# A change to a kernel

A Trainium2 kernel in Tile for eight cores. Each change is traced through the code before it is run; then its result is given, and at the end why.

## The inputs

From the reference program:

~~~python
D_MODEL = 1024
BATCH = 1
SEQ = 2048
DEPTH = 1
HEAD_DIM = 64
D_ATTN = D_MODEL // 2
D_RWKV = D_MODEL - D_ATTN
N_Q_HEADS = D_ATTN // HEAD_DIM
N_KV_HEADS = max(1, N_Q_HEADS // 4)
Q_PER_KV = N_Q_HEADS // N_KV_HEADS
D_KV = N_KV_HEADS * HEAD_DIM
WINDOW = 128
BLOCK = 128
N_BUCKETS = 32
MAX_DISTANCE = 128
N_RWKV_HEADS = D_RWKV // HEAD_DIM
LORA_DECAY = 64
LORA_ICLR = 64
LORA_GATE = 128
RWKV_COLS = 3 * D_RWKV + LORA_DECAY + LORA_ICLR + LORA_GATE
RWKV_SPLITS = (D_RWKV, 2 * D_RWKV, 3 * D_RWKV, 3 * D_RWKV + LORA_DECAY, 3 * D_RWKV + LORA_DECAY + LORA_ICLR)
D_IN = D_ATTN + 2 * D_KV + RWKV_COLS
D_FF = 4 * D_MODEL
CONV_WIDTH = 3
NORM_EPS = 1e-6
GN_EPS = 64e-5
NEG_INF = -1e30
kernel_name = "hymba_swa_sink_rwkv7_convffn_sandwich"
_drawn_inputs = setup_float32
def setup_float32(seed: int = 0) -> dict:
    key = jax.random.key(0)
    ks = jax.random.split(key, 24)
    L = DEPTH
    nrm = lambda k, shape, s: jax.random.normal(k, shape, jnp.float32) * s
    return {
        "x": jax.random.normal(ks[0], (BATCH, SEQ, D_MODEL), jnp.float32),
        "norm_mix_pre": 1.0 + nrm(ks[1], (L, D_MODEL), 0.02),
        "norm_mix_post": 1.0 + nrm(ks[2], (L, D_MODEL), 0.02),
        "norm_ffn_pre": 1.0 + nrm(ks[3], (L, D_MODEL), 0.02),
        "norm_ffn_post": 1.0 + nrm(ks[4], (L, D_MODEL), 0.02),
        "w_in": nrm(ks[5], (L, D_MODEL, D_IN), D_MODEL ** -0.5),
        "rel_bias": nrm(ks[6], (N_BUCKETS, N_Q_HEADS), 0.5),
        "sinks": nrm(ks[7], (L, N_Q_HEADS), 0.5),
        "rwkv_shift_mix": jax.random.uniform(ks[8], (L, RWKV_COLS), jnp.float32),
        "w0": jax.random.uniform(ks[9], (L, D_RWKV), jnp.float32, -5.0, 0.0),
        "w_decay_up": nrm(ks[10], (L, LORA_DECAY, D_RWKV), 0.5 * LORA_DECAY ** -0.5),
        "a0": nrm(ks[11], (L, D_RWKV), 0.1),
        "w_iclr_up": nrm(ks[12], (L, LORA_ICLR, D_RWKV), 0.5 * LORA_ICLR ** -0.5),
        "w_gate_up": nrm(ks[13], (L, LORA_GATE, D_RWKV), LORA_GATE ** -0.5),
        "k_k": 0.85 + nrm(ks[14], (L, D_RWKV), 0.05),
        "k_a": 1.0 + nrm(ks[15], (L, D_RWKV), 0.05),
        "r_k": nrm(ks[16], (L, N_RWKV_HEADS, HEAD_DIM), 0.1),
        "ln_x_g": 1.0 + nrm(ks[17], (L, D_RWKV), 0.02),
        "ln_x_b": nrm(ks[18], (L, D_RWKV), 0.02),
        "w_out": nrm(ks[19], (L, D_MODEL, D_MODEL), D_MODEL ** -0.5),
        "w_ffn_up": nrm(ks[20], (L, D_MODEL, 2 * D_FF), D_MODEL ** -0.5),
        "conv_w": nrm(ks[21], (L, CONV_WIDTH, 2 * D_FF), CONV_WIDTH ** -0.5),
        "conv_b": nrm(ks[22], (L, 2 * D_FF), 0.02),
        "w_ffn_down": nrm(ks[23], (L, D_FF, D_MODEL), D_FF ** -0.5),
    }
def setup_float32(seed=0):
    import zlib
    import numpy as np
    out = dict(_drawn_inputs(seed))
    spreads = {}
    factors = {'norm_mix_post': 3.38,
     'norm_ffn_pre': 3.603,
     'norm_ffn_post': 17.528,
     'sinks': 43.048,
     'ln_x_g': 3.685,
     'ln_x_b': 3.771,
     'conv_b': 3.479}
    for name, (base, spread) in spreads.items():
        noise = np.random.default_rng([zlib.crc32(name.encode()), seed]).standard_normal(out[name].shape)
        drawn = base * np.exp(spread * noise) if base else spread * noise
        out[name] = __import__('jax').numpy.asarray(drawn.astype(out[name].dtype))
    for name, factor in factors.items():
        out[name] = (out[name] * factor).astype(out[name].dtype)
    return out
def setup_inputs():
    return {k: jnp.asarray(v).astype(jnp.bfloat16) for k, v in setup_float32(0).items()}
~~~

## The kernel

This version passes the check below. Parts that the changes do not touch are left out, as marked.

~~~python
import numpy as np
import concourse.bass as bass
import concourse.tile as tile
from concourse import mybir
BF = mybir.dt.bfloat16
F32 = mybir.dt.float32
AF = mybir.ActivationFunctionType
ALU = mybir.AluOpType
AX = mybir.AxisListType
GROUP = [list(range(8))]
KAPPA = float(np.exp(-0.5))
NEG = -1e30
def input_shard_spec():
    return {}
def _constants():
    ident = np.eye(128, dtype=np.float32)
    bones = np.kron(np.eye(2), np.ones((64, 64))).astype(np.float32)
    center = ident - bones / 64.0
    i = np.arange(64)
    strict_u = np.tile((i[:, None] < i[None, :]).astype(np.float32), (2, 1))
    incl_u = np.tile((i[:, None] <= i[None, :]).astype(np.float32), (2, 1))
    strict_l = np.tile((i[:, None] > i[None, :]).astype(np.float32), (2, 1))
    eye2 = np.tile(np.eye(64, dtype=np.float32), (2, 1))
# ... lines 24 to 29 left out
def _bucket_onehot():
    oh = np.zeros((33, 384), np.float32)
    for x in range(384):
        rel = 255 - x
        if 0 <= rel < 128:
            if rel < 16:
                b = rel
            else:
                v = np.float32(np.log(np.float32(rel) / np.float32(16))) / np.float32(np.log(8.0)) * np.float32(16)
                b = min(16 + int(v), 31)
            oh[b, x] = 1
        else:
            oh[32, x] = 1
    return oh
def kernel(tc, ins, outs):
    import ml_dtypes
# ... lines 46 to 50 left out
    oh_dram = nc.inline_tensor(bf(_bucket_onehot()), name="c_onehot")
# ... lines 52 to 55 left out
    scratch = nc.dram_tensor("bias_scratch", (128 * 3072 + 3072,), BF)
    pid = nc.partition_id()
    W = lambda n: ins[n][0]
    x_all = ins["x"][0]
    from contextlib import ExitStack
    with ExitStack() as top:
        P = top.enter_context
        per = P(tc.tile_pool(name="per", bufs=1))
        ring = P(tc.tile_pool(name="ring", bufs=2))
        psum = P(tc.tile_pool(name="psum", bufs=5, space=bass.MemoryType.PSUM))
        uid = [0]
        def T(pool, shape, dt, name):
            return pool.tile(shape, dt, name=name, tag=name)
        acts = []
        loaded = [None]
        order = mybir.DependencyInfo(mybir.DependencyClass.NoSync, mybir.DependencyReason.DATA)
        def table(name):
            pl = nc.scalar.preload_act_table_set(name)
            for a in acts:
                tc.add_manual_dep(pl.ins, a.ins.name, order, reason="table set")
            acts.clear()
            loaded[0] = pl
        def act_fn(o_, i_, func, **kw):
            a = nc.scalar.activation(o_, i_, func, **kw)
            tc.add_manual_dep(a.ins, loaded[0].ins.name, order, reason="table set")
            acts.append(a)
        def PS(shape, dt=F32):
            uid[0] += 1
            return psum.tile(shape, dt, name="ps%d" % uid[0], tag="ps")
        def PA(shape, dt=F32):
            uid[0] += 1
            return psum.tile(shape, dt, name="pa%d" % uid[0], tag="pa", bufs=3)
        cst = T(per, [128, consts_np.shape[1]], BF, "cst")
        o = 0
        sl = {}
# ... lines 91 to 93 left out
        ident = sl["ident"]
        par = T(per, [128, 64], F32, "par")
# ... lines 96 to 98 left out
        x2 = T(per, [128, 2, 1024], BF, "x2")
        gpost = T(per, [128, 1024], BF, "gpost")
        gpost2 = T(per, [128, 1024], BF, "gpost2")
# ... lines 102 to 104 left out
        mx = mixctx.enter_context(tc.tile_pool(name="mx", bufs=1))
        mx2 = mixctx.enter_context(tc.tile_pool(name="mx2", bufs=2))
        s1ctx = ExitStack()
        s1 = s1ctx.enter_context(tc.tile_pool(name="s1", bufs=1))
        x_halo = s1.tile([128, 1024], BF, name="x_halo", tag="tC")
# ... lines 110 to 118 left out
        for n, k in (("rwkv_shift_mix", 14), ("w0", 4), ("a0", 4), ("k_k", 4), ("k_a", 4), ("r_k", 4), ("ln_x_g", 4), ("ln_x_b", 4), ("norm_mix_pre", 8), ("norm_ffn_pre", 8)):
            rows[n] = (r0, k)
            r0 += k
        def load_row(eng, n):
            r0, k = rows[n]
            src = ins[n][0]
            if n == "r_k":
                src = src.rearrange("(a b) d -> a (b d)", b=2)
            else:
                src = src.rearrange("(n p) -> n p", p=128)
            eng.dma_start(prow[r0:r0 + k, :], src)
# ... lines 130 to 132 left out
        for n in ("w0", "a0", "r_k", "ln_x_g", "ln_x_b", "norm_ffn_pre"):
            load_row(nc.gpsimd, n)
        rb = T(s1, [33, 8], BF, "rb")
        oh = T(s1, [33, 384], BF, "oh")
        nc.vector.memset(rb[32:33, :], NEG)
        nc.gpsimd.dma_start(rb[0:32, :], ins["rel_bias"][:, :])
        nc.gpsimd.dma_start(oh[:], oh_dram[:, :])
        w_rw = T(s1, [128, 8, 1792], BF, "w_rw")
        w_att = T(mx, [128, 8, 768], BF, "w_att")
        w_in_src = W("w_in").rearrange("(k p) n -> p k n", p=128)
        def load_w(c0, c1):
            nc.sync.dma_start(w_rw[:, :, c0:c1], w_in_src[:, :, 768 + c0:768 + c1])
        load_w(1536, 1792)
        wdp = T(s1, [128, 512], BF, "wdp")
        wap = T(s1, [128, 512], BF, "wap")
        wgp = T(s1, [128, 512], BF, "wgp")
        nc.vector.memset(wdp[64:128, :], 0.0)
        nc.vector.memset(wap[0:64, :], 0.0)
        nc.sync.dma_start(wdp[0:64, :], W("w_decay_up"))
        nc.sync.dma_start(wap[64:128, :], W("w_iclr_up"))
        for c0 in (512, 768, 0, 256, 1024):
            load_w(c0, c0 + (512 if c0 == 1024 else 256))
        nc.sync.dma_start(wgp[:], W("w_gate_up"))
        nc.sync.dma_start(w_att[:], w_in_src[:, :, 0:768])
        sinks = T(mx, [128, 8], BF, "sinks")
        nc.sync.dma_start(sinks[:], ins["sinks"].broadcast_to([128, 8]))
        crow = T(s1, [128, 2, 128], BF, "crow")
        cw = W("conv_w")
        for j in range(2):
# ... lines 162 to 164 left out
        nc.sync.dma_start(gpost[:], ins["norm_mix_post"].broadcast_to([128, 1024]))
        nc.sync.dma_start(gpost2[:], ins["norm_ffn_post"].broadcast_to([128, 1024]))
        rbb = s1.tile([33, 8, 128], BF, name="rbb", tag="tB")
        nc.gpsimd.tensor_copy(rbb[:], rb[:].unsqueeze(2).broadcast_to([33, 8, 128]))
        qz = T(mx, [128, 4, 2, 256], BF, "qz")
        nc.vector.memset(qz[64:128, :, 0, :], 0.0)
        nc.vector.memset(qz[0:64, :, 1, :], 0.0)
        seg16 = T(s1, [128, 16, 64], BF, "seg16")
# ... lines 173 to 178 left out
        def rsqrt_mean(pool, ss, scale, name, n=1):
            lg = pool.tile([128, n], F32, name=name + "l", tag="rsl")
            rs = pool.tile([128, n], F32, name=name + "r", tag="rsr")
            act_fn(lg[:], ss, AF.Ln, bias=epsn[:, 0:1], scale=scale)
            act_fn(rs[:], lg[:], AF.Exp, scale=-0.5)
            return rs
        MIX, W0, A0, KK, KA, RK, LG, LB, NM, NF = 0, 14, 18, 22, 26, 30, 34, 38, 42, 50
        hT = T(mx, [128, 8, 384], BF, "hT")
        def norm_t(src, dst, gain0, flag=None):
            junk = mx2.tile([128, 1024], BF, name="h", tag="h")
            ss = mx2.tile([128, 1], F32, name="ss", tag="ss")
            nc.scalar.activation(junk[:], src, AF.Square, accum_out=ss[:])
            rs = rsqrt_mean(mx2, ss[:], 1.0 / 1024, "n")
            dg = mx2.tile([128, 128], BF, name="dg", tag="dg")
            if flag is not None:
                nc.vector.tensor_scalar(dg[:], ident, rs[:], flag, ALU.mult, ALU.mult)
            else:
                nc.vector.tensor_scalar(dg[:], ident, rs[:], None, ALU.mult)
            for q in range(2):
                tp = PS([128, 4, 128])
                for k in range(4):
                    nc.tensor.matmul(tp[:, k, :], src[:, (q * 4 + k) * 128:(q * 4 + k + 1) * 128], dg[:], start=True, stop=True)
                g = par[:, gain0 + q * 4:gain0 + q * 4 + 4]
                nc.vector.tensor_tensor(dst[:, q * 4:q * 4 + 4], tp[:], g.unsqueeze(2).broadcast_to([128, 4, 128]), ALU.mult)
        pp = PA([128, 64], BF)
        nc.tensor.transpose(pp[:, 0:58], prow[:], ident[0:58, 0:58])
        nc.vector.tensor_copy(par[:, 0:58], pp[:, 0:58])
# ... lines 206 to 210 left out
        omm = T(s1, [128, 14], F32, "omm")
# ... lines 212 to 215 left out
        def shifted(m, dst):
            ps = PS([128, 257])
            for k in range(8):
                nc.tensor.matmul(ps[:], w_rw[:, k, m * 128:(m + 1) * 128], hT[:, k, 127:384], start=(k == 0), stop=(k == 7))
            tmp = mx2.tile([128, 256], F32, name="shtmp", tag="shtmp")
            nc.scalar.activation(tmp[:], ps[:, 1:257], AF.Identity, scale=omm[:, m:m + 1])
            nc.vector.scalar_tensor_tensor(dst, ps[:, 0:256], par[:, MIX + m:MIX + m + 1], tmp[:], ALU.mult, ALU.add)
        f2 = lambda t: t.rearrange("p a b -> p (a b)")
        v16 = lambda t: t[:].rearrange("p a (c b) -> p (a c) b", b=64)
        H = lambda hp: slice(hp * 64, hp * 64 + 64)
        L1 = T(s1, [128, 256], BF, "L1")
        L2 = T(s1, [128, 256], BF, "L2")
        kT = T(s1, [128, 4, 256], BF, "kT")
        rT = T(s1, [128, 4, 256], BF, "rT")
        vT = T(mx, [128, 4, 256], BF, "vT")
# ... lines 231 to 234 left out
        brep = s1.tile([128, 8, 384], BF, name="brep", tag="tA")
        for h in range(8):
            ps = PA([128, 384])
            nc.tensor.matmul(ps[:], rbb[:, h, :], oh[:], start=True, stop=True)
            if h % 2:
                nc.vector.tensor_copy(brep[:, h], ps[:])
            else:
                nc.scalar.copy(brep[:, h], ps[:])
        nc.gpsimd.dma_start(bass.AP(scratch, 0, [[3072, 128], [1, 3072]]), brep[:].rearrange("p h x -> p (h x)"))
        bias1 = T(mx, [128, 8, 256], BF, "bias1")
        nc.gpsimd.dma_start(bias1[:], bass.AP(scratch, 127, [[3071, 128], [384, 8], [1, 256]]))
        pcn = T(mx, [128, 128], BF, "pcn")
# ... lines 247 to 249 left out
        thw = T(s1, [128, 4, 256], F32, "thw")
        tha = T(s1, [128, 4, 256], BF, "tha")
        gate = T(mx, [128, 4, 256], BF, "gate")
# ... lines 253 to 261 left out
        cs = T(s1, [128, 1024], F32, "cs")
        nc.vector.tensor_tensor_scan(cs[:], f2(seg16[:]), f2(thw[:]), 0.0, ALU.mult, ALU.add)
        kkr = T(s1, [128, 4, 256], BF, "kkr")
        sqk = s1.tile([128, 4, 256], BF, name="sqk", tag="tB")
        rn = s1.tile([128, 4, 256], BF, name="rn", tag="tC")
# ... lines 267 to 279 left out
        PP = T(s1, [128, 16, 65], BF, "PP")
# ... lines 281 to 285 left out
        PT = T(mx, [128, 16], F32, "PT")
# ... lines 287 to 291 left out
        Bt = T(mx, [128, 16, 64], BF, "Bt")
        Kt = T(mx, [128, 16, 64], BF, "Kt")
        AR = T(mx, [128, 4, 2, 2, 128], BF, "AR")
# ... lines 295 to 308 left out
        for p in range(4):
            shifted(8 + p, vT[:, p])
        for q in range(2):
            ps = PS([128, 2, 256])
            for i in range(2):
                p = q * 2 + i
                nc.tensor.matmul(ps[:, i], wgp[:, p * 128:(p + 1) * 128], L2[:], start=True, stop=True)
            nc.scalar.copy(gate[:, q * 2:q * 2 + 2], ps[:])
# ... lines 317 to 327 left out
        XA = [T(mx, [128, 2, 4, 128], BF, "XA%d" % c) for c in range(2)]
        Btk = T(mx, [128, 2, 4, 128], BF, "Btk")
        Ktk = T(mx, [128, 2, 4, 128], BF, "Ktk")
        Vtk = T(mx, [128, 2, 4, 128], BF, "Vtk")
        akT = T(mx, [128, 2, 384], BF, "akT")
        avt = T(mx, [128, 3, 256], BF, "avt")
        G1 = T(mx, [128, 4, 256], BF, "G1")
        G2 = T(mx, [128, 4, 256], BF, "G2")
        def weave_proj():
            for j in range(4):
                ps = PA([128, 256])
# ... lines 339 to 355 left out
        def weave_attn():
            st = {}
            for b in range(2):
                mm = T(s2, [128, 8], F32, "mm%d" % b)
                nm = T(s2, [128, 8], F32, "nm%d" % b)
                sm = T(s2, [128, 8], F32, "sm%d" % b)
                Pm = T(s2, [128, 8, 256], BF, "Pm%d" % b)
                for j in range(4):
                    ps = PA([128, 2, 256])
                    for g in range(2):
                        nc.tensor.matmul(ps[:, g], qz[:, j, g, b * 128:(b + 1) * 128], akT[:, j // 2, b * 128:b * 128 + 256], start=True, stop=False)
                        nc.tensor.matmul(ps[:, g], ident, bias1[:, j * 2 + g, :], start=False, stop=(b == 1))
                        if b == 0:
                            nc.tensor.matmul(ps[:, g, 0:128], ident, pcn[:], start=False, stop=True)
                    nc.vector.tensor_reduce(mm[:, j * 2:j * 2 + 2], ps[:], AX.X, ALU.max)
                    skv = sinks[:, 2 * j:2 * j + 2]
                    nc.vector.tensor_tensor(mm[:, j * 2:j * 2 + 2], mm[:, j * 2:j * 2 + 2], skv, ALU.max)
                    nc.vector.tensor_scalar(nm[:, j * 2:j * 2 + 2], mm[:, j * 2:j * 2 + 2], -1.0, None, ALU.mult)
                    for g in range(2):
                        i = j * 2 + g
                        act_fn(Pm[:, i], ps[:, g], AF.Exp, bias=nm[:, i:i + 1], accum_out=sm[:, i:i + 1])
                    yield
                sk = T(s2, [128, 8], F32, "sk%d" % b)
                nc.vector.tensor_tensor(sk[:], nm[:], sinks[:], ALU.add)
                act_fn(sk[:], sk[:], AF.Exp)
                nc.vector.tensor_tensor(sm[:], sm[:], sk[:], ALU.add)
                nc.vector.reciprocal(sm[:], sm[:])
                for i in range(8):
                    nc.vector.tensor_scalar(Pm[:, i], Pm[:, i], sm[:, i:i + 1], None, ALU.mult)
                st[b] = Pm
                yield
            for b in range(2):
                Pm = st[b]
                for g in range(2):
                    tp = PA([128, 2, 4, 128], BF)
                    for kb in range(2):
                        for j in range(4):
                            nc.tensor.transpose(tp[:, kb, j, :], Pm[:, g * 4 + j, kb * 128:(kb + 1) * 128], ident)
                    ptb = mx2.tile([128, 2, 512], BF, name="ptb", tag="ptb")
                    nc.scalar.copy(ptb[:], tp[:].rearrange("p a b c -> p a (b c)"))
                    yield
                    ps = PA([128, 512])
                    for kb in range(2):
                        nc.tensor.matmul(ps[:], avt[:, b + kb, g * 128:(g + 1) * 128], ptb[:, kb], start=(kb == 0), stop=(kb == 1))
                    for hp in range(2):
                        nc.scalar.copy(attnT[H(hp), 2 * g:2 * g + 2, b * 128:(b + 1) * 128], ps[H(hp), :].rearrange("p (j h q) -> p j h q", j=2, h=2)[:, :, hp])
                    yield
        def weave_gate():
            for q in range(2):
                ps = PA([128, 512])
                nc.tensor.matmul(ps[:], sl["bones"], f2(rk[:, 2 * q:2 * q + 2]), start=True, stop=True)
                nc.vector.tensor_tensor(f2(G2[:, 2 * q:2 * q + 2]), ps[:], f2(vT[:, 2 * q:2 * q + 2]), ALU.mult)
                yield
            for p in range(4):
                nc.gpsimd.tensor_scalar(G2[:, p], G2[:, p], par[:, LB + p:LB + p + 1], None, ALU.add)
                nc.gpsimd.tensor_scalar(G1[:, p], gate[:, p], par[:, LG + p:LG + p + 1], None, ALU.mult)
            nc.gpsimd.tensor_tensor(G2[:], G2[:], gate[:], ALU.mult)
            yield
        wproj = weave_proj()
        def go(w, n=1):
            for _ in range(n):
                next(w, None)
        go(wproj, 4)
        for cj in range(2):
            def tr(src_of, dst):
                ps = PS([128, 4, 128], BF)
                for p in range(4):
                    nc.tensor.transpose(ps[:, p, :], src_of(p), ident)
                nc.scalar.copy(dst, ps[:])
            ch = lambda t: (lambda p: t[:, p * 4 + cj * 2:p * 4 + cj * 2 + 2, :].rearrange("q a b -> q (a b)"))
            tr(ch(Bt), Btk[:, cj])
            tr(ch(Kt), Ktk[:, cj])
            tr(lambda p: vT[:, p, cj * 128:(cj + 1) * 128], Vtk[:, cj])
            ps = PS([128, 4, 128], BF)
            for p in range(4):
                nc.tensor.transpose(ps[:, p, :], AR[:, p, cj, 0], ident)
            nc.vector.tensor_copy(XA[cj][:, :, :, 0:64].rearrange("q h p k -> q p h k"), ps[:].rearrange("q p (h k) -> q p h k", h=2))
        s1ctx.close()
        s2ctx = ExitStack()
        s2 = s2ctx.enter_context(tc.tile_pool(name="s2", bufs=1, reuse_waits="tile"))
        attnT = T(s2, [128, 4, 256], BF, "attnT")
        wattn = weave_attn()
# ... lines 438 to 450 left out
        for (cj, hp) in groups:
# ... lines 452 to 469 left out
            nc.vector.tensor_tensor(Ln_[g][:], lps[:], sl["sl"].unsqueeze(1).broadcast_to([128, 4, 64]), ALU.mult)
# ... lines 471 to 473 left out
            NT[g] = s2.tile([128, 4, 64], BF, name="NT%d%d" % g, tag="NT%d%d" % g, bufs=2)
            nc.vector.tensor_tensor(NT[g][:], LQb[g][:, :, 0:64], e4, ALU.add)
            cur[g] = (Ln_[g][:], LQb[g][:, :, 0:64])
        for it in range(6):
            for gi, g in enumerate(groups):
                cj, hp = g
                pn, pt = cur[g]
                if it < 5:
# ... lines 482 to 490 left out
                    pw = s2.tile([128, 4, 128], BF, name="pw%d%d" % g, tag="pw%d%d" % g, bufs=2)
# ... lines 492 to 497 left out
                if it > 0:
# ... lines 499 to 503 left out
                    nt = s2.tile([128, 4, 64], BF, name="NT%d%d" % g, tag="NT%d%d" % g, bufs=2)
# ... lines 505 to 513 left out
            go(wproj, 2)
            if it == 2:
                go(wgate, 3)
        go(wproj, 9)
# ... lines 518 to 529 left out
        U, QT = {}, {}
# ... lines 531 to 533 left out
        ARc = lambda c: AR[:, :, c // 2, 1, (c % 2) * 64:(c % 2) * 64 + 64]
        def unit_ops(c):
            cj, cp = c // 2, c % 2
            s = H(cp)
            qs = PS([128, 4, 128])
            for p in range(4):
                for hp in range(2):
                    g = (cj, hp)
                    h = H(hp)
                    Wm, Ym = WY[g][s, p, 0:64], WY[g][s, p, 64:128]
                    nc.tensor.matmul(qs[h, p, 0:64], Wm, LQb[g][s, p, 64:128], start=True, stop=True)
                    nc.tensor.matmul(qs[h, p, 64:128], Ym, LQb[g][s, p, 64:128], start=True, stop=False)
                    nc.tensor.matmul(qs[h, p, 64:128], Vtk[s, cj, p, h], LQk[g][s, p, 64:128], start=False, stop=True)
            if c == 0:
                nc.vector.tensor_tensor(Q2[:, :, 0:64], qs[:, :, 0:64], ARc(0), ALU.add)
            else:
                QT[c] = T(s2, [128, 4, 64], BF, "QT%d" % c)
                nc.vector.tensor_tensor(QT[c][:], qs[:, :, 0:64], ARc(c), ALU.add)
            nc.scalar.copy(Oloc[:, :, c * 64:(c + 1) * 64], qs[:, :, 64:128])
        def transition(c):
            cj, cp = c // 2, c % 2
            s = H(cp)
# ... lines 556 to 574 left out
            nc.scalar.copy(U[c][:, :, 64:128], ds[:, :, 64:128])
        def outputs(c, EZ):
            qs = PS([128, 4, 128])
            for p in range(4):
                for hp in range(2):
                    h = H(hp)
                    nc.tensor.matmul(qs[h, p, 0:64], EZ[h, p, 0:64], QT[c][h, p, :], start=True, stop=True)
                    nc.tensor.matmul(qs[h, p, 64:128], EZ[h, p, 64:128], QT[c][h, p, :], start=True, stop=True)
            nc.scalar.copy(Q2[:, :, c * 64:(c + 1) * 64], qs[:, :, 0:64])
            ol = Oloc[:, :, c * 64:(c + 1) * 64]
            nc.vector.tensor_tensor(ol, qs[:, :, 64:128], ol, ALU.add)
        EZs = {1: transition(0)}
        EZ = EZs[1]
# ... lines 588 to 591 left out
        for c in range(1, 4):
# ... lines 593 to 598 left out
            if c < 3:
                ez = T(s2, [128, 4, 128], BF, "EZ%d" % (c + 1))
                nc.vector.tensor_tensor(ez[:], es[:], PTv[:, :, c:c + 1].broadcast_to([128, 4, 128]), ALU.mult)
                EZ = EZs[c + 1] = ez
# ... lines 603 to 614 left out
        with tc.collective(replica_groups=GROUP, shared_outs=[every[:]], sems=1) as cc:
# ... lines 616 to 620 left out
            go(wattn, 20)
            cc.wait_inc(recv, inc, acquire=[every[:]])
        ev = every[:].rearrange("q r (p b) -> q r p b", p=4)
        Zall = T(s2, [128, 8, 256], BF, "Zall")
        zv = Zall[:].rearrange("q r (p b) -> q r p b", p=4)
        nc.gpsimd.memset(Zall[:, 0], 0.0)
        nc.vector.tensor_copy(zv[:, 1], ev[:, 0, :, 64:128])
        for j in range(1, 7):
# ... lines 629 to 633 left out
            nc.vector.tensor_tensor(zv[:, j + 1], zs[:], ev[:, j, :, 64:128], ALU.add)
        Z0 = T(s2, [128, 4, 64], BF, "Z0")
        nc.vector.tensor_copy(Z0[:].rearrange("p a b -> p (a b)"), Zall[:, bass.ds(pid, 1), :].rearrange("p a b -> p (a b)"))
        rwT = T(s2, [128, 4, 256], BF, "rwT")
        gn = []
        for q in range(2):
# ... lines 640 to 645 left out
            ob = mx2.tile([128, 512], BF, name="ob", tag="ob")
# ... lines 647 to 649 left out
        dss = []
        for q in range(2):
            dsx = PS([128, 512])
            nc.tensor.matmul(dsx[:], sl["center"], gn[q][:], start=True, stop=True)
            sqo = mx2.tile([128, 512], BF, name="sqo", tag="sqo")
            nc.scalar.activation(sqo[:], dsx[:], AF.Square)
            dss.append((dsx, sqo))
        go(wattn, 1)
        for q in range(2):
            dsx, sqo = dss[q]
            vs = PS([128, 512])
            nc.tensor.matmul(vs[:], sl["bmean"], sqo[:], start=True, stop=True)
            lg = mx2.tile([128, 512], F32, name="lgg", tag="lgg", bufs=1)
            act_fn(lg[:], vs[:], AF.Ln, bias=epsn[:, 1:2])
            rg = mx2.tile([128, 512], BF, name="rg", tag="rg")
            act_fn(rg[:], lg[:], AF.Exp, scale=-0.5)
            nc.vector.tensor_tensor(rg[:], rg[:], f2(G1[:, 2 * q:2 * q + 2]), ALU.mult)
            t1 = mx2.tile([128, 512], BF, name="t1", tag="ob")
            nc.vector.tensor_tensor(t1[:], dsx[:], rg[:], ALU.mult)
            nc.vector.tensor_tensor(f2(rwT[:, 2 * q:2 * q + 2]), t1[:], f2(G2[:, 2 * q:2 * q + 2]), ALU.add)
# ... lines 670 to 681 left out
        for t in (1, 0):
            mo = mos[t]
            ssp = mx2.tile([128, 2], F32, name="ssp", tag="ssp")
            for hf in range(2):
                sqm = mx2.tile([128, 512], BF, name="sqm", tag="sqm", bufs=1)
                nc.scalar.activation(sqm[:], mo[hf][:], AF.Square, accum_out=ssp[:, hf:hf + 1])
            sst = mx2.tile([128, 1], F32, name="sst", tag="sst")
            nc.vector.tensor_tensor(sst[:], ssp[:, 0:1], ssp[:, 1:2], ALU.add)
            rs = rsqrt_mean(mx2, sst[:], 1.0 / 1024, "m")
            for hf in range(2):
                f = slice(hf * 512, (hf + 1) * 512)
                xt = mx2.tile([128, 512], BF, name="xt", tag="xt")
# ... lines 694 to 704 left out
        table("gelu_apprx_tanh_and_others")
        cc.wait_inc(recv, inc, acquire=[hall[:]])
        ccx.close()
        nc.vector.tensor_scalar(hT2[:, :, 0:2], hall[:, bass.ds((pid + 7) % 8, 1), :].rearrange("p a (k c) -> p (a k) c", c=2), pcf[:, 0:1], None, ALU.mult)
        s2ctx.close()
        wus = W("w_ffn_up").rearrange("(k p) n -> p k n", p=128)
        wu = []
        def up_chunk(i, pool, n):
            w = pool.tile([128, 8, 2, 256], BF, name="wu%d" % i, tag="wu", bufs=n)
            for gv in range(2):
                nc.sync.dma_start(w[:, :, gv, :], wus[:, :, gv * 4096 + i * 256:gv * 4096 + (i + 1) * 256])
            wu.append(w)
# ... lines 717 to 719 left out
        ff = P(tc.tile_pool(name="ff", bufs=1))
        ff2 = P(tc.tile_pool(name="ff2", bufs=2))
# ... lines 722 to 724 left out
        wd = []
# ... lines 726 to 730 left out
        for f in range(32):
            ys = []
            for gv in range(2):
# ... lines 734 to 737 left out
                y = ff2.tile([128, 256], F32, name="y%d" % gv, tag="y%d" % gv, bufs=3)
                nc.scalar.activation(y[:], ps[:, 2:258], AF.Identity, scale=cpar[:, 128 + m:129 + m], bias=cpar[:, 192 + m:193 + m])
                nc.vector.scalar_tensor_tensor(y[:], ps[:, 1:257], cpar[:, 64 + m:65 + m], y[:], ALU.mult, ALU.add)
                yb = ff2.tile([128, 256], F32 if gv == 0 else BF, name="yb%d" % gv, tag="yb%d" % gv, bufs=3)
                nc.vector.scalar_tensor_tensor(yb[:], ps[:, 0:256], cpar[:, m:m + 1], y[:], ALU.mult, ALU.add)
                ys.append(yb)
            ga = ff2.tile([128, 256], BF, name="ga", tag="ga", bufs=3)
# ... lines 745 to 747 left out
        for t in range(2):
            fo = [PS([128, 512]) for _ in range(2)]
            ssp = ff2.tile([128, 2], F32, name="fssp", tag="fssp")
            for f in range(32):
                for hf in range(2):
                    nc.tensor.matmul(fo[hf][:], act[:, f, t * 128:(t + 1) * 128], wd[f // 4][:, f % 4, hf * 512:(hf + 1) * 512], start=(f == 0), stop=(f == 31))
            for hf in range(2):
                sqm = ff2.tile([128, 512], BF, name="fsq", tag="fsq")
                nc.scalar.activation(sqm[:], fo[hf][:], AF.Square, accum_out=ssp[:, hf:hf + 1])
            sst = ff2.tile([128, 1], F32, name="fsst", tag="fsst")
            nc.vector.tensor_tensor(sst[:], ssp[:, 0:1], ssp[:, 1:2], ALU.add)
            rs = rsqrt_mean(ff2, sst[:], 1.0 / 1024, "f")
            for hf in range(2):
                fs = slice(hf * 512, (hf + 1) * 512)
                ob = T(ff, [128, 512], BF, "outb%d%d" % (t, hf))
                tm = T(ff, [128, 512], F32, "tm%d" % hf)
                nc.vector.scalar_tensor_tensor(tm[:], fo[hf][:], rs[:], gpost2[:, fs], ALU.mult, ALU.mult)
                nc.vector.tensor_tensor(ob[:], tm[:], x2[:, t, fs], ALU.add)
                rv = T(ff, [128, 8, 512], BF, "rv%d%d" % (t, hf))
                with tc.collective(replica_groups=GROUP, shared_outs=[rv[:]], sems=1) as cc:
                    (recv,) = cc.sems
                    inc = cc.remote_dma_broadcast_einops(rv[:], ob[:], remote_sem=recv, repeat="R p f -> S p R f")
                    cc.wait_inc(recv, inc, acquire=[rv[:]])
                ov = out[0].rearrange("(r t p) f -> t p r f", t=2, p=128)[t]
                nc.sync.dma_start(ov[:, :, fs], rv[:])
~~~

## The check

Each version is built for the chip and then run in the instruction-level simulator with its race detector on. The run must end, and the outputs must be finite and agree with the reference within bounds. A version can fail by a data race, a semaphore race, a deadlock, NaN or inf, wrong values, a read of memory that it has not written, or a refusal by the build. The simulator fills memory that was never written with NaN and refuses most reads of bytes that still belong to an earlier tile. Tile gives a tile its slot at its first write; tiles of one tag take their slots in the order in which the code first writes them, while other ready work may be reordered; a deadlock over slots is found when the kernel is built.

## Change 1, to the kernel above

~~~diff
--- before.py
+++ after.py
@@ -28,7 +28,7 @@
     segm[:, 0] = 0
     return np.concatenate([ident, bones, bones / 64.0, center, strict_u, incl_u, strict_l, eye2, segm, seltok], axis=1)
 def _bucket_onehot():
-    oh = np.zeros((33, 384), np.float32)
+    oh = np.zeros((41, 384), np.float32)
     for x in range(384):
         rel = 255 - x
         if 0 <= rel < 128:
@@ -39,7 +39,7 @@
                 b = min(16 + int(v), 31)
             oh[b, x] = 1
         else:
-            oh[32, x] = 1
+            oh[33:, x] = NEG
     return oh
 def kernel(tc, ins, outs):
     import ml_dtypes
@@ -132,29 +132,33 @@
         table("natural_log_exp_and_others")
         for n in ("w0", "a0", "r_k", "ln_x_g", "ln_x_b", "norm_ffn_pre"):
             load_row(nc.gpsimd, n)
-        rb = T(s1, [33, 8], BF, "rb")
-        oh = T(s1, [33, 384], BF, "oh")
-        nc.vector.memset(rb[32:33, :], NEG)
-        nc.gpsimd.dma_start(rb[0:32, :], ins["rel_bias"][:, :])
-        nc.gpsimd.dma_start(oh[:], oh_dram[:, :])
-        w_rw = T(s1, [128, 8, 1792], BF, "w_rw")
+        w_rw = T(s1, [128, 8, 1280], BF, "w_rw")
+        w_rv = ring.tile([128, 8, 512], BF, name="w_rv", tag="wu")
         w_att = T(mx, [128, 8, 768], BF, "w_att")
         w_in_src = W("w_in").rearrange("(k p) n -> p k n", p=128)
         def load_w(c0, c1):
-            nc.sync.dma_start(w_rw[:, :, c0:c1], w_in_src[:, :, 768 + c0:768 + c1])
+            d0 = c0 if c0 < 1024 else c0 - 512
+            nc.sync.dma_start(w_rw[:, :, d0:d0 + c1 - c0], w_in_src[:, :, 768 + c0:768 + c1])
         load_w(1536, 1792)
         wdp = T(s1, [128, 512], BF, "wdp")
         wap = T(s1, [128, 512], BF, "wap")
-        wgp = T(s1, [128, 512], BF, "wgp")
+        wgp = T(mx, [128, 512], BF, "wgp")
         nc.vector.memset(wdp[64:128, :], 0.0)
         nc.vector.memset(wap[0:64, :], 0.0)
         nc.sync.dma_start(wdp[0:64, :], W("w_decay_up"))
         nc.sync.dma_start(wap[64:128, :], W("w_iclr_up"))
-        for c0 in (512, 768, 0, 256, 1024):
-            load_w(c0, c0 + (512 if c0 == 1024 else 256))
+        for c0 in (512, 768, 0, 256):
+            load_w(c0, c0 + 256)
+        nc.sync.dma_start(w_rv[:], w_in_src[:, :, 1792:2304])
         nc.sync.dma_start(wgp[:], W("w_gate_up"))
         nc.sync.dma_start(w_att[:], w_in_src[:, :, 0:768])
         sinks = T(mx, [128, 8], BF, "sinks")
+        rb = T(s1, [32, 8], BF, "rb")
+        oh = T(s1, [32, 384], BF, "oh")
+        nc.sync.dma_start(rb[:], ins["rel_bias"][:, :])
+        nc.sync.dma_start(oh[:], oh_dram[0:32, :])
+        ohn = T(s1, [8, 384], BF, "ohn")
+        nc.sync.dma_start(ohn[:], oh_dram[33:41, :])
         nc.sync.dma_start(sinks[:], ins["sinks"].broadcast_to([128, 8]))
         crow = T(s1, [128, 2, 128], BF, "crow")
         cw = W("conv_w")
@@ -164,8 +168,6 @@
         nc.sync.dma_start(crow[64:128, 1, :], W("conv_b").rearrange("(n p) -> n p", p=128))
         nc.sync.dma_start(gpost[:], ins["norm_mix_post"].broadcast_to([128, 1024]))
         nc.sync.dma_start(gpost2[:], ins["norm_ffn_post"].broadcast_to([128, 1024]))
-        rbb = s1.tile([33, 8, 128], BF, name="rbb", tag="tB")
-        nc.gpsimd.tensor_copy(rbb[:], rb[:].unsqueeze(2).broadcast_to([33, 8, 128]))
         qz = T(mx, [128, 4, 2, 256], BF, "qz")
         nc.vector.memset(qz[64:128, :, 0, :], 0.0)
         nc.vector.memset(qz[0:64, :, 1, :], 0.0)
@@ -177,8 +179,8 @@
         nc.vector.memset(seg16[:], 1.0)
         nc.vector.memset(seg16[:, :, 0:1], 0.0)
         def rsqrt_mean(pool, ss, scale, name, n=1):
-            lg = pool.tile([128, n], F32, name=name + "l", tag="rsl")
-            rs = pool.tile([128, n], F32, name=name + "r", tag="rsr")
+            lg = pool.tile([128, n], F32, name=name + "l", tag="rsl", bufs=4)
+            rs = pool.tile([128, n], F32, name=name + "r", tag="rsr", bufs=4)
             act_fn(lg[:], ss, AF.Ln, bias=epsn[:, 0:1], scale=scale)
             act_fn(rs[:], lg[:], AF.Exp, scale=-0.5)
             return rs
@@ -194,12 +196,21 @@
                 nc.vector.tensor_scalar(dg[:], ident, rs[:], flag, ALU.mult, ALU.mult)
             else:
                 nc.vector.tensor_scalar(dg[:], ident, rs[:], None, ALU.mult)
+            tps = []
             for q in range(2):
                 tp = PS([128, 4, 128])
                 for k in range(4):
                     nc.tensor.matmul(tp[:, k, :], src[:, (q * 4 + k) * 128:(q * 4 + k + 1) * 128], dg[:], start=True, stop=True)
-                g = par[:, gain0 + q * 4:gain0 + q * 4 + 4]
-                nc.vector.tensor_tensor(dst[:, q * 4:q * 4 + 4], tp[:], g.unsqueeze(2).broadcast_to([128, 4, 128]), ALU.mult)
+                g = par[:, gain0 + q * 4:gain0 + q * 4 + 4].unsqueeze(2)
+                if flag is None:
+                    nc.vector.tensor_tensor(dst[:, q * 4:q * 4 + 4], tp[:], g.broadcast_to([128, 4, 128]), ALU.mult)
+                else:
+                    nc.vector.tensor_tensor(dst[:, q * 4:q * 4 + 4, 127:128], tp[:, :, 127:128], g, ALU.mult)
+                    tps.append(tp)
+            for q, tp in enumerate(tps):
+                for k in range(4):
+                    c = gain0 + q * 4 + k
+                    nc.scalar.activation(dst[:, q * 4 + k, 0:127], tp[:, k, 0:127], AF.Identity, scale=par[:, c:c + 1])
         pp = PA([128, 64], BF)
         nc.tensor.transpose(pp[:, 0:58], prow[:], ident[0:58, 0:58])
         nc.vector.tensor_copy(par[:, 0:58], pp[:, 0:58])
@@ -215,8 +226,9 @@
         table("sigmoid_and_others")
         def shifted(m, dst):
             ps = PS([128, 257])
+            w, c = (w_rv, m - 8) if 8 <= m < 12 else (w_rw, m if m < 8 else m - 4)
             for k in range(8):
-                nc.tensor.matmul(ps[:], w_rw[:, k, m * 128:(m + 1) * 128], hT[:, k, 127:384], start=(k == 0), stop=(k == 7))
+                nc.tensor.matmul(ps[:], w[:, k, c * 128:(c + 1) * 128], hT[:, k, 127:384], start=(k == 0), stop=(k == 7))
             tmp = mx2.tile([128, 256], F32, name="shtmp", tag="shtmp")
             nc.scalar.activation(tmp[:], ps[:, 1:257], AF.Identity, scale=omm[:, m:m + 1])
             nc.vector.scalar_tensor_tensor(dst, ps[:, 0:256], par[:, MIX + m:MIX + m + 1], tmp[:], ALU.mult, ALU.add)
@@ -224,7 +236,7 @@
         v16 = lambda t: t[:].rearrange("p a (c b) -> p (a c) b", b=64)
         H = lambda hp: slice(hp * 64, hp * 64 + 64)
         L1 = T(s1, [128, 256], BF, "L1")
-        L2 = T(s1, [128, 256], BF, "L2")
+        L2 = T(mx, [128, 256], BF, "L2")
         kT = T(s1, [128, 4, 256], BF, "kT")
         rT = T(s1, [128, 4, 256], BF, "rT")
         vT = T(mx, [128, 4, 256], BF, "vT")
@@ -232,15 +244,11 @@
         shifted(13, L2[:])
         act_fn(L1[0:64], L1[0:64], AF.Tanh)
         act_fn(L2[:], L2[:], AF.Sigmoid)
-        brep = s1.tile([128, 8, 384], BF, name="brep", tag="tA")
-        for h in range(8):
-            ps = PA([128, 384])
-            nc.tensor.matmul(ps[:], rbb[:, h, :], oh[:], start=True, stop=True)
-            if h % 2:
-                nc.vector.tensor_copy(brep[:, h], ps[:])
-            else:
-                nc.scalar.copy(brep[:, h], ps[:])
-        nc.gpsimd.dma_start(bass.AP(scratch, 0, [[3072, 128], [1, 3072]]), brep[:].rearrange("p h x -> p (h x)"))
+        brow = T(s1, [8, 384], BF, "brow")
+        ps = PA([8, 384])
+        nc.tensor.matmul(ps[:], rb[:], oh[:], start=True, stop=True)
+        nc.vector.tensor_tensor(brow[:], ps[:], ohn[:], ALU.add)
+        nc.gpsimd.dma_start(bass.AP(scratch, 0, [[384, 8], [3072, 128], [1, 384]]), brow[:].unsqueeze(1).broadcast_to([8, 128, 384]))
         bias1 = T(mx, [128, 8, 256], BF, "bias1")
         nc.gpsimd.dma_start(bias1[:], bass.AP(scratch, 127, [[3071, 128], [384, 8], [1, 256]]))
         pcn = T(mx, [128, 128], BF, "pcn")
@@ -260,7 +268,9 @@
         shifted(6, kT[:, 2])
         shifted(7, kT[:, 3])
         cs = T(s1, [128, 1024], F32, "cs")
-        nc.vector.tensor_tensor_scan(cs[:], f2(seg16[:]), f2(thw[:]), 0.0, ALU.mult, ALU.add)
+        for q in range(2):
+            hs = slice(q * 512, q * 512 + 512)
+            nc.vector.tensor_tensor_scan(cs[:, hs], f2(seg16[:])[:, hs], f2(thw[:])[:, hs], 0.0, ALU.mult, ALU.add)
         kkr = T(s1, [128, 4, 256], BF, "kkr")
         sqk = s1.tile([128, 4, 256], BF, name="sqk", tag="tB")
         rn = s1.tile([128, 4, 256], BF, name="rn", tag="tC")
@@ -306,14 +316,6 @@
         shifted(2, rT[:, 2])
         shifted(3, rT[:, 3])
         nc.vector.tensor_tensor(ar6[:, :, 1], e5(rT), p5(1), ALU.mult)
-        for p in range(4):
-            shifted(8 + p, vT[:, p])
-        for q in range(2):
-            ps = PS([128, 2, 256])
-            for i in range(2):
-                p = q * 2 + i
-                nc.tensor.matmul(ps[:, i], wgp[:, p * 128:(p + 1) * 128], L2[:], start=True, stop=True)
-            nc.scalar.copy(gate[:, q * 2:q * 2 + 2], ps[:])
         rk = T(mx, [128, 4, 256], BF, "rk")
         for p in range(4):
             nc.gpsimd.tensor_scalar(rk[:, p], rT[:, p], par[:, RK + p:RK + p + 1], None, ALU.mult)
@@ -353,6 +355,11 @@
                     nc.tensor.matmul(ps[:], hT[:, k, t * 128:(t + 1) * 128], w_att[:, k, 640:768], start=(k == 0), stop=(k == 7))
                 nc.scalar.copy(avt[:, t].rearrange("p (g a d) -> p g a d", g=2, a=2), ps[:].rearrange("p (g d) -> p g d", g=2).unsqueeze(2).broadcast_to([128, 2, 2, 64]))
                 yield
+        holder = [None]
+        def mm_at(*a, **kw):
+            m = nc.tensor.matmul(*a, **kw)
+            if holder[0] is not None:
+                tc.add_manual_dep(m.ins, holder[0].ins.name, order, reason="after the state prefix step")
         def weave_attn():
             st = {}
             for b in range(2):
@@ -363,10 +370,10 @@
                 for j in range(4):
                     ps = PA([128, 2, 256])
                     for g in range(2):
-                        nc.tensor.matmul(ps[:, g], qz[:, j, g, b * 128:(b + 1) * 128], akT[:, j // 2, b * 128:b * 128 + 256], start=True, stop=False)
-                        nc.tensor.matmul(ps[:, g], ident, bias1[:, j * 2 + g, :], start=False, stop=(b == 1))
+                        mm_at(ps[:, g], qz[:, j, g, b * 128:(b + 1) * 128], akT[:, j // 2, b * 128:b * 128 + 256], start=True, stop=False)
+                        mm_at(ps[:, g], ident, bias1[:, j * 2 + g, :], start=False, stop=(b == 1))
                         if b == 0:
-                            nc.tensor.matmul(ps[:, g, 0:128], ident, pcn[:], start=False, stop=True)
+                            mm_at(ps[:, g, 0:128], ident, pcn[:], start=False, stop=True)
                     nc.vector.tensor_reduce(mm[:, j * 2:j * 2 + 2], ps[:], AX.X, ALU.max)
                     skv = sinks[:, 2 * j:2 * j + 2]
                     nc.vector.tensor_tensor(mm[:, j * 2:j * 2 + 2], mm[:, j * 2:j * 2 + 2], skv, ALU.max)
@@ -390,13 +397,15 @@
                     tp = PA([128, 2, 4, 128], BF)
                     for kb in range(2):
                         for j in range(4):
-                            nc.tensor.transpose(tp[:, kb, j, :], Pm[:, g * 4 + j, kb * 128:(kb + 1) * 128], ident)
+                            tr_ = nc.tensor.transpose(tp[:, kb, j, :], Pm[:, g * 4 + j, kb * 128:(kb + 1) * 128], ident)
+                            if holder[0] is not None:
+                                tc.add_manual_dep(tr_.ins, holder[0].ins.name, order, reason="after the state prefix step")
                     ptb = mx2.tile([128, 2, 512], BF, name="ptb", tag="ptb")
                     nc.scalar.copy(ptb[:], tp[:].rearrange("p a b c -> p a (b c)"))
                     yield
                     ps = PA([128, 512])
                     for kb in range(2):
-                        nc.tensor.matmul(ps[:], avt[:, b + kb, g * 128:(g + 1) * 128], ptb[:, kb], start=(kb == 0), stop=(kb == 1))
+                        mm_at(ps[:], avt[:, b + kb, g * 128:(g + 1) * 128], ptb[:, kb], start=(kb == 0), stop=(kb == 1))
                     for hp in range(2):
                         nc.scalar.copy(attnT[H(hp), 2 * g:2 * g + 2, b * 128:(b + 1) * 128], ps[H(hp), :].rearrange("p (j h q) -> p j h q", j=2, h=2)[:, :, hp])
                     yield
@@ -415,21 +424,6 @@
         def go(w, n=1):
             for _ in range(n):
                 next(w, None)
-        go(wproj, 4)
-        for cj in range(2):
-            def tr(src_of, dst):
-                ps = PS([128, 4, 128], BF)
-                for p in range(4):
-                    nc.tensor.transpose(ps[:, p, :], src_of(p), ident)
-                nc.scalar.copy(dst, ps[:])
-            ch = lambda t: (lambda p: t[:, p * 4 + cj * 2:p * 4 + cj * 2 + 2, :].rearrange("q a b -> q (a b)"))
-            tr(ch(Bt), Btk[:, cj])
-            tr(ch(Kt), Ktk[:, cj])
-            tr(lambda p: vT[:, p, cj * 128:(cj + 1) * 128], Vtk[:, cj])
-            ps = PS([128, 4, 128], BF)
-            for p in range(4):
-                nc.tensor.transpose(ps[:, p, :], AR[:, p, cj, 0], ident)
-            nc.vector.tensor_copy(XA[cj][:, :, :, 0:64].rearrange("q h p k -> q p h k"), ps[:].rearrange("q p (h k) -> q p h k", h=2))
         s1ctx.close()
         s2ctx = ExitStack()
         s2 = s2ctx.enter_context(tc.tile_pool(name="s2", bufs=1, reuse_waits="tile"))
@@ -474,6 +468,32 @@
             NT[g] = s2.tile([128, 4, 64], BF, name="NT%d%d" % g, tag="NT%d%d" % g, bufs=2)
             nc.vector.tensor_tensor(NT[g][:], LQb[g][:, :, 0:64], e4, ALU.add)
             cur[g] = (Ln_[g][:], LQb[g][:, :, 0:64])
+        for p in range(4):
+            shifted(8 + p, vT[:, p])
+        for q in range(2):
+            ps = PS([128, 2, 256])
+            for i in range(2):
+                p = q * 2 + i
+                nc.tensor.matmul(ps[:, i], wgp[:, p * 128:(p + 1) * 128], L2[:], start=True, stop=True)
+            nc.scalar.copy(gate[:, q * 2:q * 2 + 2], ps[:])
+        for cj in range(2):
+            def tr(src_of, dst):
+                ps = PS([128, 4, 128], BF)
+                for p in range(4):
+                    nc.tensor.transpose(ps[:, p, :], src_of(p), ident)
+                nc.scalar.copy(dst, ps[:])
+            ch = lambda t: (lambda p: t[:, p * 4 + cj * 2:p * 4 + cj * 2 + 2, :].rearrange("q a b -> q (a b)"))
+            tr(ch(Bt), Btk[:, cj])
+            tr(ch(Kt), Ktk[:, cj])
+            ps = PS([128, 4, 128], BF)
+            for p in range(4):
+                nc.tensor.transpose(ps[:, p, :], AR[:, p, cj, 0], ident)
+            nc.vector.tensor_copy(XA[cj][:, :, :, 0:64].rearrange("q h p k -> q p h k"), ps[:].rearrange("q p (h k) -> q p h k", h=2))
+        for cj in range(2):
+            ps = PS([128, 4, 128])
+            for p in range(4):
+                nc.tensor.matmul(ps[:, p, :], vT[:, p, cj * 128:(cj + 1) * 128], sl["center"], start=True, stop=True)
+            nc.scalar.copy(Vtk[:, cj], ps[:])
         for it in range(6):
             for gi, g in enumerate(groups):
                 cj, hp = g
@@ -511,10 +531,8 @@
                             s = H(cp)
                             nc.tensor.matmul(ps[s, p, :], LQk[g][s, p, 0:64], Vtk[s, cj, p, H(hp)], start=True, stop=True)
                     nc.scalar.copy(XA[cj][:, hp, :, 64:128], ps[:])
-            go(wproj, 2)
             if it == 2:
                 go(wgate, 3)
-        go(wproj, 9)
         for g in groups:
             cj, hp = g
             ws = PS([128, 4, 128])
@@ -618,7 +636,8 @@
             unit_ops(3)
             for c in range(1, 4):
                 outputs(c, EZs[c])
-            go(wattn, 20)
+            go(wproj, 9)
+            go(wattn, 4)
             cc.wait_inc(recv, inc, acquire=[every[:]])
         ev = every[:].rearrange("q r (p b) -> q r p b", p=4)
         Zall = T(s2, [128, 8, 256], BF, "Zall")
@@ -631,7 +650,8 @@
                 for hp in range(2):
                     h = H(hp)
                     nc.tensor.matmul(zs[h, p, :], ev[h, j, p, 0:64], zv[h, j, p, :], start=True, stop=True)
-            nc.vector.tensor_tensor(zv[:, j + 1], zs[:], ev[:, j, :, 64:128], ALU.add)
+            holder[0] = nc.vector.tensor_tensor(zv[:, j + 1], zs[:], ev[:, j, :, 64:128], ALU.add)
+            go(wattn, 1)
         Z0 = T(s2, [128, 4, 64], BF, "Z0")
         nc.vector.tensor_copy(Z0[:].rearrange("p a b -> p (a b)"), Zall[:, bass.ds(pid, 1), :].rearrange("p a b -> p (a b)"))
         rwT = T(s2, [128, 4, 256], BF, "rwT")
@@ -647,26 +667,19 @@
             nc.vector.tensor_tensor(ob[:], ps[:].rearrange("p a b -> p (a b)"), f2(Oloc[:, 2 * q:2 * q + 2]), ALU.add)
             gn.append(ob)
         go(wattn, 1)
-        dss = []
         for q in range(2):
-            dsx = PS([128, 512])
-            nc.tensor.matmul(dsx[:], sl["center"], gn[q][:], start=True, stop=True)
+            ob = gn[q]
             sqo = mx2.tile([128, 512], BF, name="sqo", tag="sqo")
-            nc.scalar.activation(sqo[:], dsx[:], AF.Square)
-            dss.append((dsx, sqo))
-        go(wattn, 1)
-        for q in range(2):
-            dsx, sqo = dss[q]
+            nc.scalar.activation(sqo[:], ob[:], AF.Square)
             vs = PS([128, 512])
             nc.tensor.matmul(vs[:], sl["bmean"], sqo[:], start=True, stop=True)
-            lg = mx2.tile([128, 512], F32, name="lgg", tag="lgg", bufs=1)
+            lg = mx2.tile([128, 512], F32, name="lgg", tag="lgg")
             act_fn(lg[:], vs[:], AF.Ln, bias=epsn[:, 1:2])
             rg = mx2.tile([128, 512], BF, name="rg", tag="rg")
             act_fn(rg[:], lg[:], AF.Exp, scale=-0.5)
             nc.vector.tensor_tensor(rg[:], rg[:], f2(G1[:, 2 * q:2 * q + 2]), ALU.mult)
-            t1 = mx2.tile([128, 512], BF, name="t1", tag="ob")
-            nc.vector.tensor_tensor(t1[:], dsx[:], rg[:], ALU.mult)
-            nc.vector.tensor_tensor(f2(rwT[:, 2 * q:2 * q + 2]), t1[:], f2(G2[:, 2 * q:2 * q + 2]), ALU.add)
+            nc.vector.tensor_tensor(rg[:], rg[:], ob[:], ALU.mult)
+            nc.vector.tensor_tensor(f2(rwT[:, 2 * q:2 * q + 2]), rg[:], f2(G2[:, 2 * q:2 * q + 2]), ALU.add)
         go(wattn, 20)
         mos = {}
         for t in (1, 0):
@@ -690,7 +703,7 @@
             rs = rsqrt_mean(mx2, sst[:], 1.0 / 1024, "m")
             for hf in range(2):
                 f = slice(hf * 512, (hf + 1) * 512)
-                xt = mx2.tile([128, 512], BF, name="xt", tag="xt")
+                xt = mx2.tile([128, 512], BF, name="xt", tag="xt", bufs=4)
                 nc.vector.scalar_tensor_tensor(xt[:], mo[hf][:], rs[:], gpost[:, f], ALU.mult, ALU.mult)
                 nc.vector.tensor_tensor(x2[:, t, f], xt[:], x_own[:, t, f], ALU.add)
             norm_t(x2[:, t], hT2[:, :, 2 + t * 128:130 + t * 128], NF)
@@ -748,25 +761,25 @@
         for t in range(2):
             fo = [PS([128, 512]) for _ in range(2)]
             ssp = ff2.tile([128, 2], F32, name="fssp", tag="fssp")
-            for f in range(32):
-                for hf in range(2):
-                    nc.tensor.matmul(fo[hf][:], act[:, f, t * 128:(t + 1) * 128], wd[f // 4][:, f % 4, hf * 512:(hf + 1) * 512], start=(f == 0), stop=(f == 31))
+            mg = T(ff, [128, 1024], BF, "mg%d" % t)
             for hf in range(2):
+                fs = slice(hf * 512, (hf + 1) * 512)
+                for f in range(32):
+                    nc.tensor.matmul(fo[hf][:], act[:, f, t * 128:(t + 1) * 128], wd[f // 4][:, f % 4, fs], start=(f == 0), stop=(f == 31))
                 sqm = ff2.tile([128, 512], BF, name="fsq", tag="fsq")
                 nc.scalar.activation(sqm[:], fo[hf][:], AF.Square, accum_out=ssp[:, hf:hf + 1])
+                nc.vector.tensor_tensor(mg[:, fs], fo[hf][:], gpost2[:, fs], ALU.mult)
             sst = ff2.tile([128, 1], F32, name="fsst", tag="fsst")
             nc.vector.tensor_tensor(sst[:], ssp[:, 0:1], ssp[:, 1:2], ALU.add)
             rs = rsqrt_mean(ff2, sst[:], 1.0 / 1024, "f")
-            for hf in range(2):
-                fs = slice(hf * 512, (hf + 1) * 512)
-                ob = T(ff, [128, 512], BF, "outb%d%d" % (t, hf))
-                tm = T(ff, [128, 512], F32, "tm%d" % hf)
-                nc.vector.scalar_tensor_tensor(tm[:], fo[hf][:], rs[:], gpost2[:, fs], ALU.mult, ALU.mult)
-                nc.vector.tensor_tensor(ob[:], tm[:], x2[:, t, fs], ALU.add)
-                rv = T(ff, [128, 8, 512], BF, "rv%d%d" % (t, hf))
-                with tc.collective(replica_groups=GROUP, shared_outs=[rv[:]], sems=1) as cc:
-                    (recv,) = cc.sems
-                    inc = cc.remote_dma_broadcast_einops(rv[:], ob[:], remote_sem=recv, repeat="R p f -> S p R f")
-                    cc.wait_inc(recv, inc, acquire=[rv[:]])
-                ov = out[0].rearrange("(r t p) f -> t p r f", t=2, p=128)[t]
-                nc.sync.dma_start(ov[:, :, fs], rv[:])
+            ob = [T(ff, [128, 256], BF, "outb%d%d" % (t, i)) for i in range(4)]
+            rv = [T(ff, [128, 8, 256], BF, "rv%d%d" % (t, i)) for i in range(4)]
+            ov = out[0].rearrange("(r t p) f -> t p r f", t=2, p=128)[t]
+            for i in range(4):
+                fs = slice(i * 256, (i + 1) * 256)
+                nc.vector.scalar_tensor_tensor(ob[i][:], mg[:, fs], rs[:], x2[:, t, fs], ALU.mult, ALU.add)
+            with tc.collective(replica_groups=GROUP, shared_outs=[r[:] for r in rv], sems=4) as cc:
+                incs = [cc.remote_dma_broadcast_einops(rv[i][:], ob[i][:], remote_sem=cc.sems[i], repeat="R p f -> S p R f") for i in range(4)]
+                for i in range(4):
+                    cc.wait_inc(cc.sems[i], incs[i], acquire=[rv[i][:]])
+                    nc.sync.dma_start(ov[:, :, i * 256:(i + 1) * 256], rv[i][:])
~~~

### Trace

1. The hunks in order.
 - `_bucket_onehot`: 41 rows, rows 33 to 40 hold NEG outside the window, row 32 is now zero.
 - Loads: `w_rw` shrinks to 1280 columns; new `w_rv` in `ring`, tag "wu"; `wgp` goes to `mx`; `rb`, `oh` get 32 rows; `ohn` gets 8; `rbb` goes.
 - `rsqrt_mean`: tags "rsl", "rsr" with bufs=4. `norm_t`: with a flag, column 127 first, then 0:127 on ScalarE.
 - `shifted`: picks `w_rv` for m = 8..11. `L2` goes to `mx`.
 - Bias: `brow` [8,384] replaces `brep`; one replicating DMA to `scratch`.
 - The scan of `cs` is split in two.
 - The v projections, gate matmuls and token transposes move below `s1ctx.close()`; `Vtk` becomes a matmul with `center`.
 - `holder`/`mm_at` add ordering edges; `go` calls for `wproj`, `wattn` move.
 - Group norm loses its centring matmul.
 - "lgg" gets two buffers, "xt" four; FFN tail: `mg`, four slices, one collective with four semaphores per t.

2. Bias values: who supplies the mask? `ps = rb.T @ oh` contracts 32 rows and gives [8,384]. For x=0, rel=255, so rows 0 to 31 are zero and `ohn` gives -1e30 in all 8 rows. For x=255, rel=0, bucket 0 is one and `ohn` is 0. The sum is finite. VectorE has one PSUM input there and one SBUF input, which is legal.

3. Bias addresses: the write pattern `[[384, 8], [3072, 128], [1, 384]]` gives h*384 + p*3072 + x, exactly the old element p*3072 + h*384 + x. h=7, p=127, x=383 ends at 393215, inside 396288. The reader at 127 + p*3071 + h*384 is unchanged. The source keeps partitions in dim 0 and repeats in a later step-0 dim; the Trainium skill allows a DMA source to repeat.

4. Weight columns: `load_w(1536, 1792)` gives d0=1024, columns 1024:1280. For m=12, c=8 reads 1024:1152; for m=13, c=9 reads 1152:1280. Columns 0 to 1023 come from the four loads. `w_rv` takes source 1792:2304, that is 768+1024 to 768+1536, and m=8..11 read c=0..3. All match.

5. Does `w_rv` collide with the FFN ring? Tag "wu" in `ring` has two slots, and both tiles are 8192 bytes per partition. `w_rv` is written first; a later chunk needing its slot waits for the last `shifted(11)`, which needs no FFN tile. The calls of `up_chunk` are left out; nothing printed gives a cycle.

6. `norm_t` with a flag: column 127 is written by VectorE, 0:127 by eight ScalarE copies with the gain as scale. Together they cover 128 columns. Two PSUM tiles stay live, below five.

7. Scan: the halves start at 0 and 512, both multiples of 64 where `seg16` is zero, so an initial 0.0 gives the same sums.

8. Moved block: which operands does it read after `s1ctx.close()`? `shifted(8 + p, vT[:, p])` reads `w_rv` (ring), `hT` (mx), `par` (per) and `omm[:, m:m + 1]`. The gate reads `wgp`, `L2`, both moved to `mx`. The transposes read `Bt`, `Kt`, `AR` (mx). `shtmp` is in `mx2`.

9. Where is `omm`? The printed line is `omm = T(s1, [128, 14], F32, "omm")`, and no hunk alters it. It is filled once, before the projections. So for p=0 the code reads `omm[:, 8:9]`, for p=3 `omm[:, 11:12]`, all after `s1ctx.close()` and after `s2` has been opened. In the old code all of `shifted` ran before the close. `L2` and `wgp` were carried out of `s1`; `omm` was not.

10. Could the bytes still be intact? `s2` opens with `reuse_waits="tile"` over the space `s1` gave up. `Ln_`, `LQb` and `NT` are written above the moved block in the code, `pw` and later tiles below it. If the release made at the close does not hold the late readers, an `s2` tile may own those 56 bytes by the time ScalarE reads them. If the release counts every accessor, that `s2` tile waits for `shifted(11)`; then only a tile that must be drained to free a PSUM slot ahead of it would close a cycle. The offset of `omm` cannot be formed, since lines 110 to 118 are left out. The use of a tile outside its pool's life stands as the finding.

11. Centring: does dropping the `center` matmul keep the values? `Vtk` = vT.T @ center, laid out token by channel as the transposes gave. State and outputs are linear in v along its channel, and `center` works within 64 channels, so `ob` is already centred. `G2` reads uncentred `vT`, as before. `XA` and `unit_ops` read `Vtk` after its copy.

12. Weaves: `weave_attn` yields 4+1 per b, ten, then eight. The calls give 4, then 6 in the prefix loop, then the rest, with `go(wattn, 20)` before `mos`. `go(wproj, 9)` precedes `go(wattn, 4)`; the middle of `weave_proj` is left out, but four plus three yields are printed, and two rows of `akT` would make nine. The `holder` edges point to an earlier VectorE add, so they make no cycle.

13. Group norm tail: `ob` tag "ob" keeps two buffers and two live tiles; `t1` no longer shares it. `rg` is updated in place elementwise.

14. FFN tail: `fo[0]` finishes 32 matmuls before `fo[1]` starts, each in its own bank with its own start. `mg` is written in both halves before slices 0 to 3 read it. Each `rv[i]` has its own semaphore, and the store follows its `wait_inc` with acquire. The slices cover 1024 columns.

15. Weighing: one fault stands on the printed lines: four reads of `omm` after its pool is closed and its space given to `s2`. It is met in the first moved `shifted`. Forecast: a read of memory belonging to another tile. A build refusal or a slot deadlock are the other forms it could take, and a pass remains possible if the release waits for the late readers and no early `s2` tile lies there.

Verdict before the run: it reads memory that it has not written, or goes out of bounds (chance of passing: 37 in 100).

### Result

The version deadlocked.

~~~text
concourse.bass_interp.DeadlockException: Deadlock detected!
Tile wu1_2292 (needed by I-2293, InstDMACopy from kernel.py::728) is waiting for a slot of tag 'wu' of pool 'ring' (bufs=2); all of that tag's slots are held by w_rv_148, wu0_2289.
Tile ps30_556 (needed by I-574, InstMatmult from kernel.py::460) is waiting for a slot of tag 'ps' of pool 'psum' (bufs=5); all of that tag's slots are held by ps26_519, ps27_520, ps28_521, ps29_555, ps31_557.
Tile pa127_1894 (needed by I-1895, InstMatmult from kernel.py::360) is waiting for a slot of tag 'pa' of pool 'psum' (bufs=3); all of that tag's slots are held by pa126_1882, pa76_1123, pa77_1126.
If the tiles on a line above must be live at the same time, raise bufs= for their tag or give some of them another tag.
Core 0, ins I-507, BassTilePoolBoundary (release boundary of pool s1) from kernel.py::427 deadlocked waiting for instruction I-709, InstActivation from kernel.py::233 to complete in instruction I-507
Core 0, ins I-507, BassTilePoolBoundary (release boundary of pool s1) from kernel.py::427 deadlocked waiting for instruction I-697, InstActivation from kernel.py::233 to complete in instruction I-507
Core 0, ins I-507, BassTilePoolBoundary (release boundary of pool s1) from kernel.py::427 deadlocked waiting for instruction I-3621, BassTileRelease from test.py::544 to start in instruction I-507
Core 0, ins I-508, BassTilePoolBoundary (alloc boundary of pool s2) from kernel.py::429 deadlocked waiting for instruction I-507, BassTilePoolBoundary (release boundary of pool s1) from kernel.py::427 to start in instruction I-508
Core 0, ins I-513, InstTensorCopy from kernel.py::436 deadlocked waiting for instruction I-508, BassTilePoolBoundary (alloc boundary of pool s2) from kernel.py::429 to complete in instruction I-513
Core 0, ins I-514, InstTensorCopy from kernel.py::437 deadlocked waiting for instruction I-508, BassTilePoolBoundary (alloc boundary of pool s2) from kernel.py::429 to complete in instruction I-514
[cut]
~~~

## Trying a fix

Step 9 found it: `omm` stays in `s1`. Boundary I-507 waits for I-697 and I-709, the `tmp` activations of moved `shifted` calls; I-508 for `s2`, and copies I-513 and I-514, wait behind it. `mx` outlives those readers, as `wgp` and `L2` already do.

~~~diff
--- before.py
+++ after.py
@@ -220,5 +220,5 @@
         norm_t(x_own[:, 1], hT[:, :, 256:384], NM)
         norm_t(x_halo[:], hT[:, :, 0:128], NM, pcf[:, 0:1])
-        omm = T(s1, [128, 14], F32, "omm")
+        omm = T(mx, [128, 14], F32, "omm")
         nc.vector.tensor_scalar(omm[:], par[:, MIX:MIX + 14], -1.0, 1.0, ALU.mult, ALU.add)
         oka = T(s1, [128, 4], F32, "oka")
~~~

With `omm` in `mx`, no printed reader of an `s1` tile remains below the close, so the boundary no longer depends on the moved block. The waits of wu1, ps30 and pa127 are likely consequences of it. `mx` grows by 56 bytes per partition before padding, beside 8192 freed from `w_rw`, although `s2` gains none of those for certain. A fault hidden behind the deadlock, in the left-out lines or the new collective, is the main risk. Chance of passing: 77 in 100.

The patched version passed the check.

The run confirms that moving `omm` to `mx` cures the deadlock for the check; the patched version was not run on a chip. The waits of tags "wu", "ps" and "pa" went with it, as forecast. The patch adds no ordering and gives up no part of the change; `mx` only holds 56 bytes per partition, before padding, for longer. No other printed place needs mending. The change's other hunks passed together, and none was tested alone.

## Why change 1 failed

Tile's release of a tile depends on all of its accessors, and a pool's space passes on only after those releases. Before the change every printed `shifted` call stood above `s1ctx.close()`, so the boundary needed nothing from `s2`. Slots of tag "ps" go in code order; the group tiles come first and likely drain only into `s2` tiles, so the moved projections get none. That last link rests on left-out lines.

On a chip. The build stops while the instructions are being ordered, so no program exists and nothing reaches a chip.

The trace in hindsight. Step 9 found the right tile, but step 10 did not settle what follows, and step 15 drew the wrong result. Step 10 asked whether "the release made at the close does not hold the late readers" and left it open. Step 15 then forecast a read of another tile's memory and named a slot deadlock only among the other forms.

The stale read was not available, since Tile makes `s2` wait for the late readers. Step 10 even named the closing condition, "a tile that must be drained to free a PSUM slot ahead of it", but did not follow it. The printed code pointed there. Tag "ps" has `bufs=5`, and the group loop stands above the moved block. There `nc.vector.tensor_tensor(Ln_[g][:], lps[:], ...)` likely drains a tile of that tag before `shifted` asks for one of its own; the line that makes `lps` is left out.

Step 5 found no cycle for `w_rv`. None starts there, but its slot stays held once the projections stall. Step 12 says that "four plus three yields are printed", but only one `yield` line of `weave_proj` is, without its loop header; the result does not turn on it. The patched version no longer has the fault of step 9.

To carry over. When work moves below a pool's close, check the pool of every tile the moved code reads, closures included. In Tile a reader left behind holds the pool's release. That is a deadlock if the reader itself waits for something that needs the pool opened next on that space, so ask what it waits for: its operands, and slots such as one of its PSUM tag held by earlier tiles that can drain only into that pool.
